# A change to a kernel

A Trainium2 kernel in Tile. Each change is traced through the code before it is run; then its result is given, and at the end why.

## The inputs

From the reference program:

~~~python
D_MODEL = 1024
BATCH = 1
SEQ = 512
DEPTH = 2
DEC_BATCH = 8
DEC_SEQ = 16
PAST_LEN = 1024
CHUNK = 64
GMLP_CHUNK = 128
Q_BLOCK = 128
G_A = 4
DG_A = 64
W_A = G_A * DG_A
H_B = 4
NOPE_DIM = 128
ROPE_DIM = 64
V_DIM = 128
W_B = H_B * V_DIM
Q_LORA = 384
KV_LORA = 256
ROPE_THETA = 10000.0
MLA_SCALE = (NOPE_DIM + ROPE_DIM) ** -0.5
H_C = 4
D_C = 64
W_C = H_C * D_C
SB_SCALE = D_C ** -0.5
MIX_WIDTH = W_A + W_B + W_C
W_IN_COLS = 2 * W_A + Q_LORA + KV_LORA + ROPE_DIM + 3 * W_C
D_FF = 4 * D_MODEL
ALPHA = (2 * DEPTH) ** 0.25
BETA = (8 * DEPTH) ** -0.25
EPS = 1e-5
kernel_name = 'hybrid_gmlp_mla_stickbreak_stream_step'
_drawn_inputs = setup_inputs
def setup_inputs(seed: int = 0) -> dict:
    key = jax.random.key(seed)
    ks = jax.random.split(key, 26)
    def nrm(k, shape, scale=1.0):
        return jax.random.normal(k, shape, jnp.float32) * scale
    return {
        'x_prompt': nrm(ks[0], (BATCH, SEQ, D_MODEL)),
        'x_sample': nrm(ks[1], (DEC_BATCH, DEC_SEQ, D_MODEL)),
        'cache_mla_ckv': nrm(ks[2], (DEPTH, DEC_BATCH, PAST_LEN, KV_LORA)),
        'cache_mla_krope': nrm(ks[3], (DEPTH, DEC_BATCH, PAST_LEN, ROPE_DIM)),
        'cache_sb_k': nrm(ks[4], (DEPTH, DEC_BATCH, PAST_LEN, H_C, D_C)),
        'cache_sb_v': nrm(ks[5], (DEPTH, DEC_BATCH, PAST_LEN, H_C, D_C)),
        'w_in': nrm(ks[6], (DEPTH, D_MODEL, W_IN_COLS), D_MODEL ** -0.5),
        'w_s': nrm(ks[7], (DEPTH, G_A, GMLP_CHUNK, GMLP_CHUNK), GMLP_CHUNK ** -0.5),
        'b_s': 1.0 + nrm(ks[8], (DEPTH, G_A, GMLP_CHUNK), 0.1),
        'g_cq': 1.0 + nrm(ks[9], (DEPTH, Q_LORA), 0.1),
        'g_ckv': 1.0 + nrm(ks[10], (DEPTH, KV_LORA), 0.1),
        'w_uq': nrm(ks[11], (DEPTH, Q_LORA, H_B, NOPE_DIM + ROPE_DIM), Q_LORA ** -0.5),
        'w_uk': nrm(ks[12], (DEPTH, H_B, KV_LORA, NOPE_DIM), KV_LORA ** -0.5),
        'w_uv': nrm(ks[13], (DEPTH, H_B, KV_LORA, V_DIM), KV_LORA ** -0.5),
        'g_mix': 1.0 + nrm(ks[14], (DEPTH, MIX_WIDTH), 0.1),
        'w_out': nrm(ks[15], (DEPTH, MIX_WIDTH, D_MODEL), MIX_WIDTH ** -0.5 * BETA),
        'ln1_g': 1.0 + nrm(ks[16], (DEPTH, D_MODEL), 0.1),
        'ln1_b': nrm(ks[17], (DEPTH, D_MODEL), 0.02),
        'w_up': nrm(ks[18], (DEPTH, D_MODEL, D_FF), D_MODEL ** -0.5 * BETA),
        'b_up': nrm(ks[19], (DEPTH, D_FF), 0.02),
        'w_down': nrm(ks[20], (DEPTH, D_FF, D_MODEL), D_FF ** -0.5 * BETA),
        'b_down': nrm(ks[21], (DEPTH, D_MODEL), 0.02),
        'ln2_g': 1.0 + nrm(ks[22], (DEPTH, D_MODEL), 0.1),
        'ln2_b': nrm(ks[23], (DEPTH, D_MODEL), 0.02),
    }
def setup_inputs(seed=0):
    import zlib
    import numpy as np
    out = dict(_drawn_inputs(seed))
    spreads = {}
    factors = {'b_s': 3.055, 'b_up': 7.567}
    for name, (base, spread) in spreads.items():
        noise = np.random.default_rng([zlib.crc32(name.encode()), seed]).standard_normal(out[name].shape)
        drawn = base * np.exp(spread * noise) if base else spread * noise
        out[name] = __import__('jax').numpy.asarray(drawn.astype(out[name].dtype))
    for name, factor in factors.items():
        out[name] = (out[name] * factor).astype(out[name].dtype)
    return out
~~~

## The kernel

This version passes the check below. Parts that the changes do not touch are left out, as marked.

~~~python
import math
from contextlib import ExitStack
from functools import partial
import concourse.bass as bass
import concourse.tile as tile
from concourse import mybir
from concourse._compat import with_exitstack
F32 = mybir.dt.float32
F32R = mybir.dt.float32r
BF16 = mybir.dt.bfloat16
AF = mybir.ActivationFunctionType
ALU = mybir.AluOpType
# ... lines 13 to 16 left out
D = 1024
# ... lines 18 to 22 left out
ROPE = 64
QL = 384
KL = 256
# ... lines 26 to 29 left out
SB_SCALE = 64 ** -0.5
GK0 = 2.0 * math.sqrt(2.0 / math.pi)
# ... lines 32 to 42 stand in the diff
    def __init__(self):
        self.free = dict(pe=0.0, act=0.0, dve=0.0, pool=0.0)
        self.done, self.read, self.slots = {}, {}, {}
        self.pe = self.t = 0.0
    def add(self, key, cost, out, ins):
# ... lines 48 to 59 left out
    def bank(self, tag, bufs):
        names = self.slots.get(tag, [])
        return self.read.get(names[-bufs], 0.0) if len(names) >= bufs else 0.0
# ... lines 63 to 102 left out
def weave(nc, pace, lead, fill, rate, now):
    credit, live, ready = 0.0, {"P": lead, "S": fill}, {"P": 0.0, "S": 0.0}
    while live:
        want = ["S", "P"] if credit > 0 else ["P", "S"]
        want = [k for k in want if k in live]
# ... lines 108 to 113 stand in the diff
        except StopIteration:
            del live[k]
# ... lines 116 to 119 left out
        credit = max(-CL, min(CL, credit + (c * rate[now["P"]] if k == "P" else -c)))
# ... lines 121 to 129 left out
):
# ... lines 131 to 136 left out
    rawp = ecx(tc.tile_pool(name="raw", bufs=1))
    wp = ecx(tc.tile_pool(name="w8", bufs=4))
    xp = ecx(tc.tile_pool(name="xy", bufs=1))
# ... lines 140 to 145 left out
        return p.tile([128, 1024], F32, tag="raw", name="raw" + by, bufs=n)
# ... lines 147 to 151 left out
    ident = r32(identr)
    xy = xp.tile([128, 5, D], F32, name="xy")
    def x_in(t):
        return x_sample.rearrange("b s d -> (b s) d") if t == 0 else x_prompt[0, (t - 1) * 128:t * 128]
    for t in range(5):
        ld.dma_start(xy[:, t], x_in(t))
    mhalf = cp.tile([128, 4, 4], F32, name="mhalf")
    dve.memset(mhalf, -0.5)
    xscr = drp.tile([128, 5, D], F32, name="xscr")
# ... lines 161 to 167 stand in the diff
        while flag not in flags:
            yield None
    def bank(tag):
        t = ps.tile([128, 512], F32, tag=tag, name=tag, bufs=BUFS[tag])
        pace.new_bank(tag, t.tensor.name, BUFS[tag])
        return t
    def at(tag, *xs):
        return max([pace.bank(tag, BUFS[tag])] + [x if isinstance(x, float) else ready(x) for x in xs])
    def pool_of(name, side=None):
        return tc.tile_pool(name=name, bufs=1, reuse_waits="tile", **({"side": side} if side else {}))
    def tr(out, in_):
        pe.transpose(out, in_, ident)
    def trr(out, in_):
        pe.transpose(out.bitcast(F32R), in_, identr)
    def sub(out, a, b, eng=None):
        (eng or dve).tensor_tensor(out, a, r32(b), ALU.subtract)
    def split(hi, lo, src, lo_eng=None):
        act.copy(hi, src)
        sub(lo, src, hi, lo_eng)
    def mm3(out, ah, al, bh, bl, start, stop):
        pe.matmul(out, ah, bh, start=start, stop=False)
        pe.matmul(out, ah, bl, start=False, stop=False)
        pe.matmul(out, al, bh, start=False, stop=stop)
    def load_w(src, a, n, wpool=None, tag="w8", bufs=4, by="P"):
        raw = stage(by)
        rv = raw[:, : a * n].rearrange("p (a n) -> p a n", n=n)
        ld.dma_start(rv, src)
        w = (wpool or wp).tile([128, 2, 1024], F32R, tag=tag, name=tag, bufs=bufs)
        hi = w[:, 0, : a * n].rearrange("p (a n) -> p a n", n=n)
        lo = w[:, 1, : a * n].rearrange("p (a n) -> p a n", n=n)
        split(hi, lo, rv)
        return hi, lo
    def rstd_of(ss, k, n):
        t = sm.tile([128, 4], F32, tag="rs1", name="rs1")
        pool.tensor_scalar(t[:, :n], ss, k, EPS, ALU.mult, ALU.add)
# ... lines 203 to 205 left out
    def bcast(src, n, p=None, tag="gain", bufs=1):
        t = p.tile([128, n], F32, tag=tag, name=tag, bufs=bufs) if p else stage("S")[:, :n]
        ld.dma_start(t, src.partition_broadcast(128))
        return t
# ... lines 210 to 213 left out
    def mask_of(pl, i, by):
        m = pl.tile([128, 128], F32R, name="mask")
        raw = stage(by)[:, :128]
        ld.dma_start(raw, c_mask[:, i])
        act.copy(m, raw)
        return m
    junk = cp.tile([128, 512], BF16, name="junk")
    def rms_to(out, src, g, n):
        ss = sm.tile([128, 1], F32, tag="ss", name="ss")
        act.activation(junk[:, :n], src, AF.Square, accum_out=ss)
        r = rstd_of(ss, 1.0 / n, 1)
        dve.scalar_tensor_tensor(out, src, r[:, 0:1], g, ALU.mult, ALU.mult)
# ... lines 226 to 241 left out
    def rope_apply(out, src, rope, t, pl, nh):
        t1 = pl.tile([128, nh, 64], F32, tag="rp1", name="rp1")
        t2 = pl.tile([128, nh, 64], F32, tag="rp2", name="rp2")
        cc = rope[:, 0, t].unsqueeze(1).to_broadcast([128, nh, 64])
# ... lines 246 to 258 left out
        act.activation(a, a, AF.Exp, scale=-1.0)
# ... lines 260 to 268 left out
    def store_new(l, t, o):
        ld.dma_start(tok(o_ckvp, o_ckvs, l, t, "s c -> s c", "b s c -> (b s) c"), o[:, :KL])
        ld.dma_start(tok(o_krp, o_krs, l, t, "s c -> s c", "b s c -> (b s) c"), o[:, KL:KL + ROPE])
    def store_kv(l, t, i, o):
        op, os = ((o_kp, o_ks), (o_vp, o_vs))[i]
        ld.dma_start(tok(op, os, l, t, "s h d -> s (h d)", "b s h d -> (b s) (h d)"), o)
    def latent_to(o, pa, g, rope, t, pl):
        rms_to(o[:, :KL], pa[:, :KL], g, KL)
        rope_apply(o[:, KL:KL + ROPE].unsqueeze(1), pa[:, KL:].unsqueeze(1), rope, t, pl, 1)
    def load_wq(l, a, *where):
        src = w_uq[l].rearrange("(k p) h d -> p k (h d)", p=128)[:, :, a * 384:(a + 1) * 384]
        us = [load_w(src[:, s0:s1], s1 - s0, 384, *where) for s0, s1 in ((0, 2), (2, 3))]
        return [(us[k // 2][0][:, k % 2], us[k // 2][1][:, k % 2]) for k in range(3)]
    def y_rows(i):
        r = (0, 768, 256, 512)[i]
        return slice(r, r + 256)
    def gm_weights(l, pl, v, tag):
        wsn = stage("P")[:, :512].rearrange("p (g c) -> p g c", g=4)
        wsT = pl.tile([128, 2, 4, 128], F32R, tag="wsT", name="wsT")
        bsc = pl.tile([128, 4], F32, tag="bsc", name="bsc")
        if v == 0:
            ld.dma_start(wsn, w_s[l].rearrange("g i j -> i g j"))
            ld.dma_start(bsc, b_s[l].rearrange("g i -> i g"))
            pool.memset(r32(wsT[64:128, :, :, 0:64]), 0.0)
# ... lines 293 to 299 left out
        pt = bank(tag)
        for g in range(4):
            tr(pt[:, g * 128:(g + 1) * 128], wsn[:, g])
        pv = pt.rearrange("p (g c) -> p g c", c=128)
# ... lines 304 to 309 left out
    def gm_group(l, t0, nt, ws, gmx, pl, tag):
        wsT, bsc = ws
        ts = slice(t0, t0 + nt)
# ... lines 313 to 346 left out
    def p_layer(l):
        tiles = (1, 2, 3, 4, 0) if l else (0, 1, 2, 3, 4)
# ... lines 349 to 358 left out
        def project(c0, n):
            units = list(units_of(c0, n, "P"))
            for t in tiles:
# ... lines 362 to 364 left out
                    accumulate(pa[:, :n], t, *u)
                yield t, pa[:, :n]
# ... lines 367 to 373 stand in the diff
                    accumulate(pas[t][:, :n], t, k0, k1, wh, wl)
                    if k1 == 8:
                        yield t, pas[t][:, :n]
        now["P"] = f"in{l}"
        xin_cm = pool_of(f"xin{l}", "left")
        xin = xin_cm.__enter__()
        XT = xin.tile([128, 2, 8, 512], F32R, name="xT")
        xS = xin.tile([128, 2, 8, 128], F32R, name="xS")
# ... lines 382 to 394 left out
        for t, pa in project(O_CQ, QL):
# ... lines 396 to 408 left out
        for t, pa in project(O_CKV, KL + ROPE):
# ... lines 410 to 417 left out
        def dense():
# ... lines 419 to 436 left out
            def gmlp():
                gmx = bcast(g_mix[l, 0:256], 256, den, "gmxa")
                act.activation(xy[:, :, 0:512], xy[:, :, 0:512], AF.Gelu_apprx_tanh)
                with tc.high_priority():
                    tc.keep_in_program_order(act.preload_act_table_set("natural_log_exp_and_others"))
                for v, groups in ((1, ((0, 1),)), (0, ((1, 2), (3, 2)))):
                    ws = yield from gm_weights(l, den, v, "acc")
                    for t0, nt in groups:
                        yield from gm_group(l, t0, nt, ws, gmx, den, "acc")
# ... lines 446 to 456 stand in the diff
        om_cm = pool_of(f"om{l}", "left")
        om = om_cm.__enter__()
        XT = om.tile([128, 2, 8, 512], F32R, name="yT")
        bup = om.tile([128, FF // 128], F32, name="bup")
        ld.dma_start(bup, b_up[l].rearrange("(f p) -> p f", p=128))
        g1, b1, bd = (bcast(x[l], D, om, "hT", 4) for x in (ln1_g, ln1_b, b_down))
        def cols(t):
            return slice((t - 1) * 128, t * 128)
# ... lines 465 to 508 left out
        ws = [wup(0), wup(1)]
# ... lines 510 to 552 left out
        om_cm.__exit__(None, None, None)
    def load_wkv(l, a, mp):
        raw = stage("P")
        for i, src in enumerate((w_uk, w_uv)):
            for k in range(2):
                ld.dma_start(raw.rearrange("p (i k h n) -> p i k h n", i=2, k=2, h=2)[:, i, k],
                             src[l, 2 * a:2 * a + 2, k * 128:(k + 1) * 128].rearrange("h p n -> p h n"))
        w = mp.tile([128, 2, 1024], F32R, tag="wkv", name="wkv")
        split(w[:, 0], w[:, 1], raw)
        return w.rearrange("p e (i k c) -> p e i k c", i=2, k=2)
    def lane_pmla(l):
        mp_cm = pool_of(f"pmla{l}", "left")
        mp = mp_cm.__enter__()
        krT = mp.tile([128, 2, 512], F32R, name="krT")
        rope, mask = rope_of(mp, 1, 4), mask_of(mp, 1, "P")
        gmx = bcast(g_mix[l, 256:768], 512, mp, "gmxb")
        W, KN, VM, CQ, CK, QR, QT, QX, PP = {}, {}, {}, {}, {}, {}, {}, {}, {}
        def q_tr(a, tp):
            if tp == 0:
                W[a] = load_wq(l, a), load_wkv(l, a, mp)
            cT = CQ[a, tp] = mp.tile([128, 2, 3, 256], F32R, tag="cqT", name="cqT")
            cq = stage("P")[:, :2 * QL].rearrange("p (t c) -> p t c", t=2)
            ld.dma_start(cq, cqd[:, 2 * tp + 1:2 * tp + 3])
# ... lines 576 to 582 left out
        def k_tr(a, tp):
# ... lines 584 to 586 left out
            if a == 0:
                kd = mp.tile([128, 2, 2, 2, 64], F32R, tag="d2", name="kd2")
# ... lines 589 to 596 left out
            if a == 0:
                yield at("acc", kd)
                pt = bank("acc")
                for i in range(4):
                    trr(pt[:, i * 128:(i + 1) * 128], kd[:, i // 2, i % 2].rearrange("p a d -> p (a d)"))
                act.copy(krT[:, :, tp * 256:(tp + 1) * 256].rearrange("p i (t c) -> p i t c", t=2),
                         pt.rearrange("p (t i c) -> p i t c", t=2, i=2))
        def k_mm(a, tp):
            cT = CK.pop((a, tp))
# ... lines 606 to 612 stand in the diff
                c = slice(h * 128, (h + 1) * 128)
                for k in range(2):
                    mm3(pa[:, h * 256:(h + 1) * 256], w[:, 0, 0, k, c], w[:, 1, 0, k, c], cT[:, 0, k], cT[:, 1, k], k == 0, k == 1)
            c = slice(tp * 256, (tp + 1) * 256)
            split(KN[a][:, 0, :, c], KN[a][:, 1, :, c], pa.rearrange("p (h c) -> p h c", h=2))
            yield at("acc")
            pa = bank("acc")
            for i in range(2):
# ... lines 621 to 627 stand in the diff
            pa = bank("acc")
            for i in range(2):
                c = slice(i * 128, (i + 1) * 128)
                o = pa[:, i * 128:(i + 1) * 128].rearrange("p (h d) -> p h d", h=2)
                for k in range(3):
                    wh, wl = (x.rearrange("p (h d) -> p h d", h=2)[:, :, NOPE:] for x in wq[k])
                    mm3(o, cT[:, 0, k, c], cT[:, 1, k, c], wh, wl, k == 0, k == 2)
            qr = mp.tile([128, 4, 64], F32, tag="qr", name="qr")
# ... lines 636 to 638 left out
            for i in range(2):
                hs = slice(2 * i, 2 * i + 2)
                cc = rope[:, 0, t + i].unsqueeze(1).to_broadcast([128, 2, 64])
# ... lines 642 to 646 left out
            qd = QR[a, tp] = mp.tile([128, 4, 2, 64], F32R, tag="d2", name="qd1")
            split(qd[:, :, 0], qd[:, :, 1], qr)
        def q_nope(a, tp):
            cT, wq = CQ.pop((a, tp)), W[a][0]
# ... lines 651 to 656 left out
            qT = QT[a, tp] = mp.tile([128, 2, 2, 256], F32R, tag="qT", name="qT", bufs=2)
            split(qT[:, 0], qT[:, 1], pa.rearrange("p (h c) -> p h c", h=2))
        def q_x(a, tp):
            qd = QR.pop((a, tp))
            qrT = QX[a, tp] = mp.tile([128, 4, 128], F32R, tag="qrT", name="qrT", bufs=2)
            yield at("acc", qd)
            pt = bank("acc")
            for i in range(4):
                trr(pt[:, i * 128:(i + 1) * 128], qd[:, i].rearrange("p a d -> p (a d)"))
            act.copy(qrT, pt.rearrange("p (h c) -> p h c", c=128))
        def heads(qt):
            return ((0, 1),) if qt < 2 else ((0,), (1,))
        def s_st(a, qt):
            nk = (qt + 1) * 128
            qT, qrT, knT = QT[a, qt // 2], QX[a, qt // 2], KN[a]
            c = slice((qt % 2) * 128, (qt % 2) * 128 + 128)
            lr = mp.tile([128, 2], F32, tag="lr", name="lr", bufs=3)
            pp = []
            for hs in heads(qt):
                yield at("acc", qT, qrT, knT)
                s_ = bank("acc")
                n = len(hs)
                for g, h in enumerate(hs):
                    o = s_[:, g * nk:(g + 1) * nk]
                    mm3(o, qT[:, 0, h, c], qT[:, 1, h, c], knT[:, 0, h, :nk], knT[:, 1, h, :nk], True, False)
                    for i in range(2):
                        pe.matmul(o, qrT[:, 2 * (qt % 2) + h], krT[:, i, :nk], start=False, stop=False)
                    pe.matmul(o[:, nk - 128:], identr, mask, start=False, stop=True)
                p = mp.tile([128, 512], F32, tag="p", name="p", bufs=4)
                m = mp.tile([128, 2], F32, tag="m", name="m", bufs=2)
                dve.tensor_reduce(m[:, :n], s_[:, :n * nk].rearrange("p (g c) -> p g c", g=n), AX.X, ALU.max)
                dve.tensor_scalar(m[:, :n], m[:, :n], -MLA_SCALE, None, ALU.mult)
                for g, h in enumerate(hs):
                    o = slice(g * nk, (g + 1) * nk)
                    act.activation(p[:, o], s_[:, o], AF.Exp, bias=m[:, g:g + 1], scale=MLA_SCALE, accum_out=lr[:, h:h + 1])
                pp.append(p)
            dve.reciprocal(lr, lr)
            PP[a, qt] = pp, lr
        late = []
        def p_st(a, qt):
            nk = (qt + 1) * 128
            pp, r = PP.pop((a, qt))
            for j, (p, hs) in enumerate(zip(pp, heads(qt))):
                n = len(hs) * nk
                yield at("acc", p)
                pt = bank("acc")
                for i in range(n // 128):
                    tr(pt[:, i * 128:(i + 1) * 128], p[:, i * 128:(i + 1) * 128])
                pT = mp.tile([128, 2, 512], F32R, tag="pT", name="pT", bufs=2)
                split(pT[:, 0, :n], pT[:, 1, :n], pt[:, :n])
                late.append(partial(p_v, a, qt, j, hs, pT, r))
                if len(late) > 1:
                    yield from late.pop(0)()
        pys = {}
        def p_v(a, qt, j, hs, pT, r):
            t = qt + 1
            nk = (qt + 1) * 128
            vM = VM[a]
            yield at("acc", pT, vM)
            if j == 0:
# ... lines 717 to 730 stand in the diff
        rest = [(k_mm, 0), (q_nope, 0), (q_x, 0), (q_tr, 1), (k_tr, 1), (s_st, 0), (q_rope, 1), (s_st, 1), (k_mm, 1),
                (p_st, 0), (q_nope, 1), (q_x, 1), (p_st, 1), (s_st, 2), (s_st, 3)]
        last = [(p_st, 2), (p_st, 3)]
        order = [(f, 0, i) for f, i in first + rest]
        order += [x for f, g in zip(first, last + [None]) for x in ((f[0], 1, f[1]),) + (((g[0], 0, g[1]),) if g else ())]
        order += [(f, 1, i) for f, i in rest + last]
        for f, a, i in order:
            if f is k_mm and i == 0:
                while late:
                    yield from late.pop(0)()
            yield from f(a, i)
# ... lines 742 to 754 stand in the diff
        def prep_q(qt):
# ... lines 756 to 794 stand in the diff
            n = ng * (qt + 1)
            w = W.pop(u)
            yield at(tt, w)
# ... lines 798 to 804 stand in the diff
            wT = WT.pop(u)
            yield at(yt_ if h0 == 0 else "none", wT)
            if h0 == 0:
                pys[qt] = bank(yt_)
            py = pys[qt]
            for g in range(ng):
# ... lines 811 to 830 stand in the diff
        made = 1
        for u in range(nu + 2):
            if u < nu:
                while units[u][0] >= made:
# ... lines 835 to 837 left out
                if made < 4 and units[min(u + 2, nu - 1)][0] >= made:
                    yield from preps[made - 1]
# ... lines 840 to 851 stand in the diff
        pa = bank(tag)
        for k in range(3):
            mm3(pa[:, :384], cT[:, 0, k], cT[:, 1, k], wq[k][0], wq[k][1], k == 0, k == 2)
        pv = pa[:, :384].rearrange("p (h d) -> p h d", d=192)
        qn = pl.tile([128, 2, 128], F32, tag="qn", name="qn")
        act.copy(qn, pv[:, :, 0:128])
        rope_apply(qr, pv[:, :, 128:192], rope, 0, pl, 2)
        yield at(ttag, qn)
        pt = bank(ttag)
# ... lines 861 to 863 left out
    def s_prep(l, prep, ql):
        qlT, qrS, cnT, cnh, krN = ql
        qT0 = prep.tile([128, 2, 2, 2, 128], F32R, name="qT0")
        qr0 = prep.tile([128, 4, 64], F32, name="qr0")
        cT = prep.tile([128, 2, 3, 128], F32R, tag="kT3", name="cqT")
        ring["S"] = prep, RAW["prep"]
        rope = rope_of(prep, 0, 1)
        cq0 = prep.tile([128, QL], F32, name="cq0")
        ld.dma_start(cq0, cqd[:, 0])
        ck0 = prep.tile([128, KL + ROPE], F32, name="ck0")
        ld.dma_start(ck0, ckd[:, 0])
        yield at("sC")
        pt = bank("sC")
        for k in range(3):
            tr(pt[:, k * 128:(k + 1) * 128], cq0[:, k * 128:(k + 1) * 128])
        split(cT[:, 0], cT[:, 1], pt[:, :384].rearrange("p (k c) -> p k c", c=128))
        for a in range(2):
            wq = load_wq(l, a, prep, "wS", 2, "S")
            yield from queries(prep, cT, wq, rope, qT0[:, a], qr0[:, 2 * a:2 * a + 2], "sC", "sC")
        wuT = prep.tile([128, 2, 4, 256], F32R, tag="xS", name="wuT")
        raw = stage("S")
        rv = raw.rearrange("p (k h n) -> p k h n", k=2, h=4)
        for k in range(2):
            ld.dma_start(rv[:, k], w_uk[l].rearrange("h (k p) n -> p k h n", p=128)[:, k])
        for g in range(2):
            yield at("sC")
            pt = bank("sC")
            for i in range(4):
                h, k = 2 * g + i // 2, i % 2
                tr(pt[:, i * 128:(i + 1) * 128], rv[:, k, h])
            split(wuT[:, 0, 2 * g:2 * g + 2], wuT[:, 1, 2 * g:2 * g + 2], pt.rearrange("p (h c) -> p h c", c=256))
        qd = prep.tile([128, 2, 4, 2, 64], F32R, name="qd")
        for i in range(2):
            split(qd[:, 0, :, i], qd[:, 1, :, i], qr0)
        for i in range(2):
            yield at("sC", qd)
            pt = bank("sC")
            for h in range(4):
                trr(pt[:, h * 128:(h + 1) * 128], qd[:, i, h].rearrange("p a d -> p (a d)"))
            act.copy(qrS[:, :, i], pt.rearrange("p (h b q) -> p b h q", h=4, b=NB))
        for ct in range(2):
            yield at("sC", wuT, qT0)
            pa = bank("sC")
            c = slice(ct * 128, (ct + 1) * 128)
            for h in range(4):
                mm3(pa[:, h * 128:(h + 1) * 128], wuT[:, 0, h, c], wuT[:, 1, h, c], qT0[:, h // 2, 0, h % 2],
                    qT0[:, h // 2, 1, h % 2], True, True)
            split(qlT[:, ct, :, 0], qlT[:, ct, :, 1], pa.rearrange("p (h b q) -> p b h q", h=4, b=NB))
        kd = prep.tile([128, 2, 64], F32R, name="kd")
        split(kd[:, 0], kd[:, 1], ck0[:, KL:])
        yield at("sC", ck0)
        pt = bank("sC")
        for k in range(2):
            tr(pt[:, k * 128:(k + 1) * 128], ck0[:, k * 128:(k + 1) * 128])
        split(cnT[:, 0], cnT[:, 1], pt[:, :256].rearrange("p (k c) -> p k c", c=128))
        split(cnh[:, 0], cnh[:, 1], ck0[:, :KL])
        yield at("sC", kd)
        pt = bank("sC")
        trr(pt[:, :128], kd.rearrange("p a d -> p (a d)"))
        act.copy(krN, pt[:, :128])
    def cache_T(pl, rv):
        c4 = pl.tile([128, 2, 2, 256], F32R, tag="cT", name="cT", bufs=2)
        pt = bank("sC")
        for ct in range(2):
            for i in range(2):
                tr(pt[:, (2 * ct + i) * 128:(2 * ct + i + 1) * 128], rv[:, i, ct * 128:(ct + 1) * 128])
        pv = pt.rearrange("p (a c) -> p a c", a=2)
# ... lines 931 to 933 left out
        return pl.tile([128, 512], F32, tag="raw" + which, name="raw" + which, bufs=n)
# ... lines 935 to 942 left out
    def weights_T(pl, p):
        pTs = pl.tile([128, 9, 2, 2, 64], F32R, tag="pTs", name="pTs")
        for c0 in range(0, 9, 4):
# ... lines 946 to 948 left out
            for i in range(n):
                tr(pt[:, i * 128:(i + 1) * 128], p[:, (c0 + i) * 128:(c0 + i + 1) * 128])
            split(pTs[:, c0:c0 + n, :, 0], pTs[:, c0:c0 + n, :, 1],
                  pt[:, :n * 128].rearrange("p (i j c) -> p i j c", j=2, c=64))
# ... lines 953 to 958 stand in the diff
                pe.matmul(o, q[ct], c4[:, 0, ct], start=(ct == 0), stop=False)
                pe.matmul(o, q[ct], c4[:, 1, ct], start=False, stop=(ct == 1 and kr is None))
            if kr is not None:
                pe.matmul(o, q[2], kr[:, 256 * hf:256 * hf + 256], start=False, stop=True)
            if hf:
                fold_to(s2[64 * j:64 * j + 64, 512 * c:512 * c + 512], s_, 512, pl)
        def fresh(j, q, s_):
# ... lines 966 to 971 left out
        for j in range(2):
            q = q_of(j)
            for c in range(2):
                kr = None
                if kr_of:
                    turned = kr_of(j, c)
                s_ = None
                for hf in range(2):
                    yield at("sC")
                    c4 = cache_T(pl, load_cache(pl, src(j, c)[:, 2 * hf:2 * hf + 2], "K", n))
                    if late:
                        yield at("none", late[0].args[4])
                        late.pop(0)()
# ... lines 985 to 992 stand in the diff
        yield at("none", late[0].args[4])
        late.pop()()
        dve.tensor_tensor(s2[:, 1024:], s2[:, 1024:], msk, ALU.add)
    def sample_values(pl, pTs, src, new, done, n):
        o = pl.tile([128, 256], F32, tag="o", name="o")
        late = []
        def block(po, w, c, hf, v):
# ... lines 1000 to 1007 left out
        for j in range(2):
            po = None
            w = [pTs[:, kt, j].rearrange("p a c -> p (a c)") for kt in range(9)]
            for c in range(2):
                for hf in range(2):
                    rv = load_cache(pl, src(j, c)[:, 2 * hf:2 * hf + 2], "V", n)
                    v = pl.tile([128, 2, 2, 256], F32R, tag="cN", name="cN", bufs=2)
                    dve.tensor_copy(v[:, 0], rv)
                    sub(v[:, 1], rv, v[:, 0], pool)
                    while late:
# ... lines 1018 to 1025 stand in the diff
            yield ready(late[0].args[-1])
            late.pop(0)()
# ... lines 1028 to 1035 left out
    def lane_smla(l, ql):
        qlT, qrS, cnT, cnh, krN = ql
# ... lines 1038 to 1045 left out
        def front(pr):
            s2 = st[pr] = smp.tile([128, 1152], F32, tag="s2", name="s2", bufs=2)
            def kr_of(j, c):
                krs = smp.tile([128, 4, ROPE], F32, tag="krs", name="krs")
                ld.dma_start(krs, cache_mla_krope[l, 2 * pr + j, 512 * c:512 * c + 512].rearrange("(p k) d -> p k d", k=4))
                kd = smp.tile([128, 4, 2, ROPE], F32R, tag="kds", name="kds")
# ... lines 1052 to 1064 left out
        def mid(pr):
            lr = smp.tile([128, 1], F32, tag="lr", name="lr", bufs=2)
# ... lines 1067 to 1096 left out
        gmx = bcast(g_mix[l, 256:768], 512, smp, "rawV", KV["smla"][1])
        yield at("sC", ols, wuv[1])
        py = bank("sC")
# ... lines 1100 to 1106 left out
    def lane_ssb(l):
        sp_cm = pool_of(f"ssb{l}", "right")
        sp = sp_cm.__enter__()
# ... lines 1110 to 1116 left out
        pt = bank("sC")
        for k in range(2):
            tr(pt[:, k * 128:(k + 1) * 128], cs[:, k * 128:(k + 1) * 128])
        for k in range(2):
            for hf in range(2):
                p_ = slice(64 * hf, 64 * hf + 64)
# ... lines 1123 to 1128 left out
        pt = bank("sC")
# ... lines 1130 to 1147 left out
        def back(pr):
            pTs = yield from weights_T(sp, st.pop(pr))
            def done(o):
# ... lines 1151 to 1154 left out
                pv = pf[:, :256].rearrange("p (c j h q) -> p c j h q", c=2, j=2, h=4)
                for ct in range(2):
                    for hf in range(2):
                        p_ = slice(64 * hf, 64 * hf + 64)
# ... lines 1159 to 1162 left out
        pt = bank("sC")
# ... lines 1164 to 1168 left out
    def s_layer(l):
# ... lines 1170 to 1177 left out
        prep = prep_cm.__enter__()
# ... lines 1179 to 1187 left out
    def s_out_mlp(l):
# ... lines 1189 to 1193 left out
        yT = so.tile([128, 2, 8, 128], F32R, tag="xS", name="yTS")
# ... lines 1195 to 1199 left out
        for c in range(2):
            yield at("sC")
            pa = bank("sC")
            for i in range(4):
                wh, wl = load(w_out[l, y_rows(i), c * 512:(c + 1) * 512])
                yield ready(wl, yT)
                for k in (2 * i, 2 * i + 1):
                    mm3(pa, yT[:, 0, k], yT[:, 1, k], wh[:, k % 2], wl[:, k % 2], k == 0, k == 7)
            xs = xy[:, 0, c * 512:(c + 1) * 512]
            dve.scalar_tensor_tensor(xs, xs, ALPHA, pa, ALU.mult, ALU.add)
        layer_norm(xy[:, 0], bcast(ln1_g[l], D), bcast(ln1_b[l], D))
        now["S"] = f"mlp{l}"
        xT = so.tile([128, 2, 8, 128], F32R, tag="xS", name="x1TS")
        yield at("sC", pace.t)
# ... lines 1214 to 1221 stand in the diff
            for f in range(4):
                src = w_down[l, (f0 + f) * 128:(f0 + f + 1) * 128].rearrange("p (a c) -> p a c", a=1)
                wh, wl = load_w(src, 1, 1024, so, "wS", 3, "S")
                yield ready(wl, ht)
                for hf in range(2):
                    o = slice(hf * 512, (hf + 1) * 512)
                    mm3(down[hf], ht[:, 0, f], ht[:, 1, f], wh[:, 0, o], wl[:, 0, o], f0 + f == 0, f0 + f == 31)
# ... lines 1229 to 1252 left out
        for hf in range(2):
# ... lines 1254 to 1269 left out
def _constants():
    import numpy as np
    neg = np.float32(-1e30)
    ident = np.eye(128, dtype=np.float32)
# ... lines 1274 to 1283 left out
    mask = np.zeros((128, 2, 128), np.float32)
# ... lines 1285 to 1287 left out
    same = x[None, :] // QS == 6 + p[:, None] // 64
# ... lines 1289 to 1292 left out
def kernel(**inputs):
# ... lines 1294 to 1302 left out
    for name, a in given.items():
        arrays[f"in_{name}_dram"] = a
        args.append(nc.dram_tensor(f"in_{name}_dram", a.shape, _mybir.dt.from_np(a.dtype), kind="ExternalInput").ap())
    for i, shape in enumerate(_OUTS):
        args.append(nc.dram_tensor(f"out_{i}_dram", shape, F32, kind="ExternalOutput").ap())
# ... lines 1308 to 1311 left out
~~~

## The check

Each version is built for the chip and then run in the instruction-level simulator with its race detector on. The run must end, and the outputs must be finite and agree with the reference within bounds. A version can fail by a data race, a semaphore race, a deadlock, NaN or inf, wrong values, a read of memory that it has not written, or a refusal by the build. The simulator fills memory that was never written with NaN and refuses most reads of bytes that still belong to an earlier tile. Tile gives a tile its slot at its first write; tiles of one tag take their slots in the order in which the code first writes them, while other ready work may be reordered; a deadlock over slots is found when the kernel is built.

## Change 1, to the kernel above

~~~diff
--- before.py
+++ after.py
@@ -32,11 +32,13 @@
 GK1 = GK0 * 0.044715
 O_U, O_V, O_CQ, O_CKV, O_C = 0, 256, 512, 896, 1216
 RATE = {"in0": 0.4, "pm0": 1.0, "psb0": 1.0, "out0": 0.5, "mlp0": 0.4, "in1": 0.4, "pm1": 1.0, "psb1": 1.0, "out1": 0.5, "mlp1": 0.4}
-WM = 1.0, 0.8
+WM = 1.0, 1.2
 CL = 6.0
 KV = {"smla": (2, 2), "ssb": (3, 3)}
 RAW = {"P": 3, "den": 3, "prep": 3, "so": 4}
 FW = 3.0
+def _mark(nc, name):
+    pass
 def r32(ap):
     return ap.bitcast(F32)
 class Pace:
@@ -108,6 +110,7 @@
         able = [k for k in want if ready[k] is not None and ready[k] <= pace.free["pe"]]
         some = [k for k in want if ready[k] is not None]
         k = able[0] if able else min(some, key=lambda k: ready[k]) if some else want[0]
+        _mark(nc, f"{k}:{now[k]}")
         p0 = pace.pe
         try:
             ready[k] = next(live[k])
@@ -161,7 +164,7 @@
     cqd = drp.tile([128, 5, QL], F32, name="cqd")
     ckd = drp.tile([128, 5, KL + ROPE], F32, name="ckd")
     ccd = drp.tile([128, 5, 768], F32, name="ccd")
-    BUFS = {"none": 1, "acc": 3, "sC": 5}
+    BUFS = {"none": 1, "acc": 3, "sC": 3, "x": 2}
     now = {"P": "in0", "S": "start0"}
     flags = set()
     def wait(flag):
@@ -367,7 +370,7 @@
         def stream(c0, n):
             pas = {}
             for k0, k1, wh, wl in units_of(c0, n, "S"):
-                for t, tag in zip(tiles, ("sC", "sC", "sC", "sC", "sC")):
+                for t, tag in zip(tiles, ("sC", "sC", "sC", "x", "x")):
                     yield at(tag if k0 == 0 else "none", wl), None
                     if k0 == 0:
                         pas[t] = bank(tag)
@@ -446,11 +449,15 @@
             yield from lanes(pace, (chunks(), 30.0), (gmlp(), 6.0))
             den_cm.__exit__(None, None, None)
         now["P"] = f"pm{l}"
+        sbs_cm = pool_of(f"sbs{l}", "left")
+        sbs = sbs_cm.__enter__()
+        sbg, sbm = bcast(g_mix[l, 768:1024], 256, sbs, "gmxc"), mask_of(sbs, 0, "P")
         yield from lanes(pace, (lane_pmla(l), WM[0]), (dense(), WM[1]))
-        xin_cm.__exit__(None, None, None)
         flags.add(f"mix{l}")
         now["P"] = f"psb{l}"
-        yield from lane_psb(l, "acc", "acc", "acc")
+        yield from lane_psb(l, (XT, xS, sbg, sbm), "x", "acc", "acc")
+        sbs_cm.__exit__(None, None, None)
+        xin_cm.__exit__(None, None, None)
         now["P"] = f"out{l}"
         yield from p_out_mlp(l)
     def p_out_mlp(l):
@@ -606,7 +613,7 @@
             w = W[a][1]
             if tp == 0:
                 KN[a] = mp.tile([128, 2, 2, 512], F32R, tag="knT", name="knT")
-                VM[a] = mp.tile([128, 2, 4, 256], F32R, tag="vM", name="vM")
+                VM[a] = mp.tile([128, 4, 2, 2, 128], F32R, tag="vM", name="vM")
             yield at("acc", cT, w)
             pa = bank("acc")
             for h in range(2):
@@ -621,7 +628,8 @@
                 c = slice(i * 128, (i + 1) * 128)
                 for k in range(2):
                     mm3(pa[:, i * 256:(i + 1) * 256], cT[:, 0, k, c], cT[:, 1, k, c], w[:, 0, 1, k], w[:, 1, 1, k], k == 0, k == 1)
-            split(VM[a][:, 0, 2 * tp:2 * tp + 2], VM[a][:, 1, 2 * tp:2 * tp + 2], pa.rearrange("p (t c) -> p t c", t=2))
+            ts = slice(2 * tp, 2 * tp + 2)
+            split(VM[a][:, ts, :, 0], VM[a][:, ts, :, 1], pa.rearrange("p (t h d) -> p t h d", t=2, h=2))
         def q_rope(a, tp):
             cT, wq = CQ[a, tp], W[a][0]
             yield at("acc", cT, wq[2][1])
@@ -717,14 +725,14 @@
                 pys[a] = bank("acc")
             py = pys[a]
             for g, h in enumerate(hs):
-                d = slice(h * 128, (h + 1) * 128)
                 for i in range(qt + 1):
                     b = slice(g * nk + i * 128, g * nk + (i + 1) * 128)
-                    mm3(py[:, d], pT[:, 0, b], pT[:, 1, b], vM[:, 0, i, d], vM[:, 1, i, d], i == 0, i == qt)
+                    pe.matmul(py[:, h * 256:(h + 1) * 256], pT[:, 0, b], vM[:, i, h].rearrange("p e d -> p (e d)"), start=(i == 0), stop=False)
+                    pe.matmul(py[:, h * 256:h * 256 + 128], pT[:, 1, b], vM[:, i, h, 0], start=False, stop=(i == qt))
+                yh = xy[:, t, 512 + 256 * a + 128 * h:640 + 256 * a + 128 * h]
+                act.activation(yh, py[:, h * 256 + 128:h * 256 + 256], AF.Copy, scale=r[:, h:h + 1])
+                dve.scalar_tensor_tensor(yh, py[:, h * 256:h * 256 + 128], r[:, h:h + 1], yh, ALU.mult, ALU.add)
             if hs[-1] == 1:
-                dve.tensor_tensor(xy[:, t, 512 + 256 * a:768 + 256 * a].rearrange("p (h d) -> p h d", h=2),
-                                  py[:, :256].rearrange("p (h d) -> p h d", h=2),
-                                  r.unsqueeze(2).to_broadcast([128, 2, 128]), ALU.mult)
                 if a == 1:
                     rms_to(xy[:, t, 512:1024], xy[:, t, 512:1024], gmx, 512)
         first = [(q_tr, 0), (k_tr, 0), (q_rope, 0)]
@@ -742,13 +750,21 @@
         while late:
             yield from late.pop(0)()
         mp_cm.__exit__(None, None, None)
-    def lane_psb(l, zt, tt, yt_):
+    def lane_psb(l, room, zt, tt, yt_):
+        XT, xS, gmx, mask = room
+        kT = XT[:, 0, 0:4].rearrange("p (e k) c -> p e k c", e=2)
+        qP = [XT[:, 0, i:i + 2].rearrange("p e (k f c) -> p e k f c", k=2, f=2) for i in (4, 6)]
+        for x in qP:
+            for hf in range(2):
+                pool.memset(r32(x[64 * hf:64 * hf + 64, :, :, 1 - hf]), 0.0)
+        vS = XT[:, 1, 0:4].rearrange("p q (h e d) -> p q h e d", h=4, e=2)
+        wTs = [XT[:, 1, i:i + 2] for i in (4, 6)]
         sp_cm = pool_of(f"sbp{l}", "left")
         sp = sp_cm.__enter__()
-        gmx = bcast(g_mix[l, 768:1024], 256, sp, "gmxc")
-        mask = mask_of(sp, 0, "P")
-        kS = sp.tile([128, 4, 512], F32R, name="kS")
-        vS = sp.tile([128, 2, 4, 256], F32R, name="vS")
+        ws, aa = ([r32(xS[:, e]).rearrange("p (i k) c -> p i (k c)", i=2)[:, i] for i in range(2)] for e in range(2))
+        ws += [sp.tile([128, 512], F32, name="w") for _ in range(2)]
+        aa += [sp.tile([128, 512], F32, name="a") for _ in range(2)]
+        wTs += [sp.tile([128, 2, 512], F32R, name="wT") for _ in range(1)]
         qTs, pys = {}, {}
         units = [(0, 0, 4), (1, 0, 2), (1, 2, 2)] + [(qt, h, 1) for qt in (2, 3) for h in range(4)]
         W, WT = {}, {}
@@ -756,39 +772,30 @@
             s = slice(qt * 128, (qt + 1) * 128)
             cc = stage("P")[:, :768]
             ld.dma_start(cc, ccd[:, qt + 1])
-            kn = sp.tile([128, 4, 2, 64], F32R, tag="kn", name="kn")
-            split(kn[:, :, 0], kn[:, :, 1], cc[:, 256:512].rearrange("p (h d) -> p h d", d=64))
-            split(vS[:, 0, qt], vS[:, 1, qt], cc[:, 512:768])
-            qn = sp.tile([128, 2, 4, 2, 64], F32R, tag="qn", name="qn")
-            qv = cc[:, 0:256].rearrange("p (h d) -> p h d", d=64)
-            for i in range(2):
-                act.activation(qn[:, 0, :, i], qv, AF.Copy, scale=SB_SCALE)
-                dve.scalar_tensor_tensor(qn[:, 1, :, i], qv, SB_SCALE, r32(qn[:, 0, :, i]), ALU.mult, ALU.subtract)
-            yield at(tt, kn)
+            yield at(tt)
             pt = bank(tt)
-            for h in range(4):
-                trr(pt[:, h * 128:(h + 1) * 128], kn[:, h].rearrange("p a d -> p (a d)"))
-            act.copy(kS[:, :, s], pt.rearrange("p (h c) -> p h c", c=128))
-            qT = qTs[qt] = sp.tile([128, 2, 4, 128], F32R, tag="qT", name="qT", bufs=2)
-            for i in range(2):
-                yield at(tt, qn)
-                pt = bank(tt)
-                for h in range(4):
-                    trr(pt[:, h * 128:(h + 1) * 128], qn[:, i, h].rearrange("p a d -> p (a d)"))
-                act.copy(qT[:, i], pt.rearrange("p (h c) -> p h c", c=128))
+            for k in range(4):
+                tr(pt[:, k * 128:(k + 1) * 128], cc[:, k * 128:(k + 1) * 128])
+            pv = pt.rearrange("p (a c) -> p a c", c=128)
+            q = qTs[qt] = qP[qt % 2]
+            for hf in range(2):
+                p_ = slice(64 * hf, 64 * hf + 64)
+                act.activation(q[p_, 0, :, hf], pv[p_, 0:2], AF.Copy, scale=SB_SCALE)
+                dve.scalar_tensor_tensor(q[p_, 1, :, hf], pv[p_, 0:2], SB_SCALE, r32(q[p_, 0, :, hf]), ALU.mult, ALU.subtract)
+            split(kT[:, 0, :, s], kT[:, 1, :, s], pv[:, 2:4])
+            split(vS[:, qt, :, 0], vS[:, qt, :, 1], cc[:, 512:768].rearrange("p (h d) -> p h d", d=64), pool)
         def scores(u):
             qt, h0, ng = units[u]
             nk = (qt + 1) * 128
             qT = qTs[qt]
-            yield at(zt, qT, kS)
+            yield at(zt, qT, kT)
             z = bank(zt)
             for g in range(ng):
                 zz = z[:, g * nk:(g + 1) * nk]
-                pe.matmul(zz, qT[:, 0, h0 + g], kS[:, h0 + g, :nk], start=True, stop=False)
-                pe.matmul(zz, qT[:, 1, h0 + g], kS[:, h0 + g, :nk], start=False, stop=False)
+                k, hf = divmod(h0 + g, 2)
+                mm3(zz, qT[:, 0, k, hf], qT[:, 1, k, hf], kT[:, 0, k, :nk], kT[:, 1, k, :nk], True, False)
                 pe.matmul(zz[:, nk - 128:nk], identr, mask, start=False, stop=True)
-            w = W[u] = sp.tile([128, 512], F32, tag="w", name="w", bufs=3)
-            a = sp.tile([128, 512], F32, tag="a", name="a", bufs=2)
+            w, a = W[u], _ = ws[u % 4], aa[u % 4]
             stick_weights(w[:, :ng * nk], z[:, :ng * nk], a[:, :ng * nk], [(g * nk, nk) for g in range(ng)])
         def transposed(u):
             qt, h0, ng = units[u]
@@ -798,7 +805,7 @@
             pt = bank(tt)
             for i in range(n):
                 tr(pt[:, i * 128:(i + 1) * 128], w[:, i * 128:(i + 1) * 128])
-            wT = WT[u] = sp.tile([128, 2, 512], F32R, tag="wT", name="wT", bufs=2)
+            wT = WT[u] = wTs[u % 3]
             split(wT[:, 0, :n * 128], wT[:, 1, :n * 128], pt[:, :n * 128])
         def values(u):
             qt, h0, ng = units[u]
@@ -811,20 +818,14 @@
                 h = h0 + g
                 for i in range(qt + 1):
                     b = slice((g * (qt + 1) + i) * 128, (g * (qt + 1) + i + 1) * 128)
-                    mm3(py[0:64, h * 128:(h + 1) * 128], vS[:, 0, i, h * 64:(h + 1) * 64],
-                        vS[:, 1, i, h * 64:(h + 1) * 64], wT[:, 0, b], wT[:, 1, b], i == 0, i == qt)
+                    pe.matmul(py[:, h * 128:(h + 1) * 128], wT[:, 0, b], vS[:, i, h].rearrange("p a d -> p (a d)"), start=(i == 0), stop=False)
+                    pe.matmul(py[:, h * 128:h * 128 + 64], wT[:, 1, b], vS[:, i, h, 0], start=False, stop=(i == qt))
             if h0 + ng == 4:
-                yt = sp.tile([64, 512], F32, tag="yt", name="yt")
-                act.copy(yt, py[0:64])
-                ends.append((qt, yt))
-        ends = []
-        def end():
-            qt, yt = ends.pop(0)
-            yield at(tt, yt)
-            pt = bank(tt)
-            for h in range(4):
-                pe.transpose(pt[:, h * 64:(h + 1) * 64], yt[:, h * 128:(h + 1) * 128], ident[0:64, 0:64])
-            rms_to(xy[:, qt + 1, 256:512], pt[:, :256], gmx, 256)
+                pv = py.rearrange("p (h a d) -> p h a d", h=4, a=2)
+                yt = xy[:, qt + 1, 256:512].rearrange("p (h d) -> p h d", d=64)
+                act.copy(yt, pv[:, :, 1])
+                dve.tensor_tensor(yt, pv[:, :, 0], yt, ALU.add)
+                rms_to(xy[:, qt + 1, 256:512], xy[:, qt + 1, 256:512], gmx, 256)
         yield from prep_q(0)
         preps = [prep_q(qt) for qt in range(1, 4)]
         nu = len(units)
@@ -840,12 +841,8 @@
                     made += 1
             if 0 <= u - 1 < nu:
                 yield from transposed(u - 1)
-            if ends:
-                yield from end()
             if 0 <= u - 2 < nu:
                 yield from values(u - 2)
-        while ends:
-            yield from end()
         sp_cm.__exit__(None, None, None)
     def queries(pl, cT, wq, rope, qT, qr, tag, ttag):
         yield at(tag, cT, wq[2][1])
@@ -953,6 +950,7 @@
         return pTs
     def sample_scores(pl, s2, src, q_of, new, msk, n, kr_of=None, kr_new=None):
         late = []
+        acc = "sC" if kr_of else "x"
         def block(j, q, s_, hf, c4, kr, c):
             o = s_[:, 256 * hf:256 * hf + 256]
             for ct in range(2):
@@ -985,8 +983,8 @@
                     if kr_of and not hf:
                         kr = yield from turned()
                     if s_ is None:
-                        yield at("sC")
-                        s_ = bank("sC")
+                        yield at(acc)
+                        s_ = bank(acc)
                     late.append(partial(block, j, q, s_, hf, c4, kr, c))
             yield at("sC")
             fresh(j, q, bank("sC"))
@@ -1018,8 +1016,8 @@
                         yield ready(late[0].args[-1])
                         late.pop(0)()
                     if po is None:
-                        yield at("sC")
-                        po = bank("sC")
+                        yield at("x")
+                        po = bank("x")
                     late.append(partial(block, po, w, c, hf, v))
             late.append(partial(fresh, po, w, j, new))
         while late:
@@ -1214,8 +1212,8 @@
         transpose_x(xy[:, 0], xT[:, 0], xT[:, 1], "sC")
         pool.tensor_scalar(xy[:, 0], xy[:, 0], ALPHA, 0.0, ALU.mult, ALU.add)
         pool.tensor_tensor(xy[:, 0], xy[:, 0], bcast(b_down[l], D), ALU.add)
-        yield at("sC")
-        down = [bank("sC") for _ in range(2)]
+        yield at("x")
+        down = [bank("x") for _ in range(2)]
         hts = []
         def down_mm(f0):
             ht = hts.pop(0)
~~~

### Trace

1. The hunks in the diff's order.
- `WM` goes from 0.8 to 1.2, and `_mark` is an empty function called in `weave`.
- `BUFS` goes from acc 3 + sC 5 to acc 3 + sC 3 + x 2.
- `stream` takes three sC banks and two x banks.
- `p_layer` opens pool `sbs` before `lane_pmla` and closes `xin` after `lane_psb`, which receives `(XT, xS, sbg, sbm)` and z tag `x`.
- `VM` becomes [128, 4, 2, 2, 128], and `p_v` computes two half products in one 256-column matmul.
- `lane_psb` puts kT, qP, vS, two wT, two w and two a into XT and xS. `end()` is removed.
- `sample_scores` (ssb only), `sample_values` and the sample MLP's `down` move to tag x.

2. PSUM total: 3 + 3 + 2 = 8 banks of [128, 512] fp32, which are 2 KiB each. The tag `none` is passed only to `at`; no printed line allocates it. The limit of eight is met exactly. `stream` takes tiles 1 to 5 of `zip` from sC, sC, sC, x, x. Three and two equal the two buffer counts, so all five partial sums can be open together.

3. Layout of XT [128, 2, 8, 512]. `kT` is rows 0:4 of half 0. `qP` is rows 4:6 and 6:8 of half 0. `vS` is rows 0:4 of half 1. The two wT are rows 4:6 and 6:8 of half 1. These are disjoint. xS [128, 2, 8, 128] gives two [128, 512] fp32 views per half, ws from half 0 and aa from half 1, also disjoint.

4. Are the zero halves of q correct? The memset for hf = 0 clears partitions 0:64 at f = 1, and for hf = 1 it clears partitions 64:128 at f = 0. `q[p_, 0, :, hf]` writes only the complementary places. After the transpose of `cc` columns k*128 onward, partition 64*hf + d holds head 2k + hf. `divmod(h0 + g, 2)` gives the same k and hf. A 128-row contraction against `kT[:, 0, k, :nk]` therefore adds zero times the other head's keys. Those keys are finite and written for all columns below nk, because `prep_q` has run for each earlier tile. The lo half of q is cleared by the same memset, since its e dimension is a full slice.

5. Reuse of q: qt 0 and 2 share qP[0], and qt 1 and 3 share qP[1]. Units are 0 | 1, 2 | 3 to 6 | 7 to 10. The lookahead `units[min(u + 2, nu - 1)][0] >= made` prepares qt 2 at u = 1, when only unit 0 used qP[0]. It prepares qt 3 at u = 5, when units 1 and 2 are past. The overwrites follow the readers in the code, so Tile's tracked dependencies order them.

6. Reuse of w, a and wT. `w, a = W[u], _ = ws[u % 4], aa[u % 4]` assigns the pair to both targets, so W[u] is the weight view. In trip u, scores(u), transposed(u-1) and values(u-2) run. Buffer u % 4 is rewritten at u + 4, after its transpose at u + 1. wTs[u % 3] is written in trip u + 1, read in trip u + 2 and rewritten in trip u + 4. No live value is lost.

7. Do the extra tiles have slots? `ws += [sp.tile([128, 512], F32, name="w") for _ in range(2)]` gives two tiles without a tag in a pool with `bufs=1`; `aa` does the same. If both calls fell under one default tag, ws[3] would be first written at u = 3 while ws[2] still has accessors at u = 10. Those wait for z banks behind unit 3, which would be a cycle. The language derives the default tag from the variable name, and no variable receives each tile in a comprehension. No printed line settles what `name` does to the tag. Elsewhere rotating tiles carry an explicit tag besides the name, such as `tag="ss", name="ss"`, and most single-use tiles carry only a name. That is consistent with separate slots but does not prove them. This stays the open risk.

8. Values in psb. `wT[:, 0, b]` is [keys, queries] as stationary operand, and `vS[:, i, h]` flattened is 128 contiguous columns, hi then lo. The first matmul gives w_hi·v_hi and w_hi·v_lo; the second adds w_lo·v_hi to the first 64. Every head opens with i == 0 as start, and its group ends before the next head starts. The Trainium skill's PSUM page says a start clears the bits of the whole bank but no data, so finished heads remain. At the end `act.copy(yt, pv[:, :, 1])` and the DVE add of `pv[:, :, 0]` form the sum with one PSUM input. The result is [query, head, d], which the removed transposes used to produce.

9. pmla values. `VM` is split as [128, 2, 2, 128] for hi and lo, matching `pa` as (t h d). py uses h*256 up to 512 columns, one bank. Head 0 is complete before head 1's start. The act line writes the hi·lo part times r, and the DVE line adds the other part times r. `r` is a [128, 1] fp32 slice, a pointer scale that the ScalarE page allows. For qt >= 2 the two heads arrive in separate calls and `pys[a]` persists. `a == 1` still normalises after both heads of both groups.

10. Engine legality. The pool engine touches XT by memset, and touches `vS` by `split(..., pool)` with source `cc` in SBUF, so no PSUM operand reaches it. The memsets go through `r32`, as `gm_weights` does for its matmul operand. The kT split subtracts on DVE from PSUM with one SBUF input. All are fp32-sized.

11. Could sharing tag x between P and S lock up? `down` holds both x banks through the sample MLP. A z of `lane_psb` traced in between waits for their release. The remaining `down_mm` calls need ht, wS weights and sC banks, none fed by z or by acc. Ready work may pass the waiting z, so down finishes and z follows. `po` and the ssb s_ hold one x bank each time and, once they hold it, depend on their own lane only.

12. sC with three buffers in smla. s_ holds one, while cache_T and `turned()` each use a bank that is read out by copies. The first write of s_ is in the late block, after the next cache_T has written, and the third bank allows that. The omitted lanes take sC banks too, but the printed ones release them by a copy or another read-out.

13. Pools and space. The left order is xin, sbs, then mp or sbp, closed in reverse. psb before held about 51.5 KiB: gain 1, mask 0.5, kS 8, vS 8, kn 2, qn 4, qT 8, w 6, a 4, wT 8, yt 2. Now xin 40, sbs 1.5 and sbp 12 make 53.5. pmla grows by 1.5 KiB. Growth is small and the full total cannot be formed. XT and xS are last read by `dense` and the projections, traced before psb, and tracked dependencies hold the overwrites. `ready` already receives views, such as `wq[2][1]`.

14. Weighing. The numerics, bank counts and reuse distances close. The remaining danger is the untagged pair in step 7, a certain slot deadlock if the name alone made a shared tag; second is space. The counts 2, 2 and 1 fit views plus separate tiles. The riskiest new access is the overwrite of XT by the psb operands, closed by `xin_cm.__exit__` coming after `lane_psb` and by the tracked readers. The forecast is a pass, with moderate confidence.

Verdict before the run: it passes the check (chance of passing: 62 in 100).

### Result

The version deadlocked.

~~~text
DeadlockException: Deadlock detected!
Tile a_2203 (needed by I-2632, InstActivation from kernel.py::87) is waiting for a slot of tag 'a' (without tag= or offset=, a tile's tag is its name) of pool 'sbp0' (bufs=1); all of that tag's slots are held by a_2202.
Tile rawP_3733 (needed by I-3734, InstDMACopy from kernel.py::197) is waiting for a slot of tag 'raw' of pool 'raw' (bufs=3); all of that tag's slots are held by rawP_2779, rawP_3723, rawP_3728.
Tile rawV_3159 (needed by I-3160, InstDMACopy from kernel.py::934) is waiting for a slot of tag 'rawV' (without tag= or offset=, a tile's tag is its name) of pool 'smla0' (bufs=2); all of that tag's slots are held by rawV_3079, rawV_3088.
Tile cN_3081 (needed by I-3082, InstTensorCopy from kernel.py::87) is waiting for a slot of tag 'cN' (without tag= or offset=, a tile's tag is its name) of pool 'smla0' (bufs=2); all of that tag's slots are held by cN_2983, cN_3000.
Tile rawK_3520 (needed by I-3521, InstDMACopy from kernel.py::934) is waiting for a slot of tag 'rawK' (without tag= or offset=, a tile's tag is its name) of pool 'smla0' (bufs=2); all of that tag's slots are held by rawK_3456, rawK_3494.
Tile krs_3621 (needed by I-3622, InstDMACopy from kernel.py::1048) is waiting for a slot of tag 'krs' (without tag= or offset=, a tile's tag is its name) of pool 'smla0' (bufs=1); all of that tag's slots are held by krs_3509.
Tile kds_3511 (needed by I-3512, InstTensorCopy from kernel.py::87) is waiting for a slot of tag 'kds' (without tag= or offset=, a tile's tag is its name) of pool 'smla0' (bufs=1); all of that tag's slots are held by kds_3453.
If the tiles on a line above must be live at the same time, raise bufs= for their tag or give some of them another tag.
  line 1306, in kernel: with _tile.TileContext(nc, schedule_with_timeline_sim=True) as tc:
~~~

## Trying a fix

Step 7 found this fault: `a_2202` and `a_2203` are the two `aa` tiles, both under tag `a` of pool `sbp0` with `bufs=1`. The `ws` comprehension repeats the slip under tag `w`. Each pair lives together and needs two slots.

~~~diff
--- before.py
+++ after.py
@@ -763,6 +763,6 @@
         sp = sp_cm.__enter__()
         ws, aa = ([r32(xS[:, e]).rearrange("p (i k) c -> p i (k c)", i=2)[:, i] for i in range(2)] for e in range(2))
-        ws += [sp.tile([128, 512], F32, name="w") for _ in range(2)]
-        aa += [sp.tile([128, 512], F32, name="a") for _ in range(2)]
+        ws += [sp.tile([128, 512], F32, name="w", bufs=2) for _ in range(2)]
+        aa += [sp.tile([128, 512], F32, name="a", bufs=2) for _ in range(2)]
         wTs += [sp.tile([128, 2, 512], F32R, name="wT") for _ in range(1)]
         qTs, pys = {}, {}
~~~

With two slots for `w` and two for `a`, each of the four tiles keeps its own slot until its last use, and unit 3 can start. The single `wT` tile needs no change. The pool `sbp0` grows by 4 KiB per partition to the 12 KiB that step 13 counted, less than the `pmla0` tiles printed. The remaining risk is a second deadlock over the shared `x` banks, or a wrong value that this one hid. Chance of passing: 80 in 100.

The patched version was refused by the build.

~~~text
DOES NOT COMPILE: [INTERNAL_ERROR] [NCC_INLA001] Unhandled exception with message: === BIR verification failed ===
Reason: Instruction output is consumed by FP32r matmult I-184 but is not rounded to FP32r
Instruction: I-2305
Opcode: Activation
Instruction Source: (Activation: I-2305)Source Kernel "kernel:"File "kernel.py",line 87
Output index: 0
Argument AP:
Access Pattern: [[2048,128],[1,512]]
Offset: 1024
Memory Location: {xS_97}@SB<0,117376>(128x8192)#Internal DebugInfo: <xS_97||[128, 2, 8, 128]>
[cut]
~~~

### A second try, on top of the first

The first fault is gone: no deadlock is reported, and a build rule that it hid now shows. Activation I-2305 writes `xS_97` at offset 1024 in rows of 2048 elements, the start of `xS[:, 1]`. That is `aa[0]`, an fp32 view made by `r32(xS[:, e])` in `lane_psb`. Matmul I-184 consumes `xS` as FP32r, and the verifier demands that the activation round its output. The view of `xS[:, 0]` used for `ws` has the same fault. Writing them as FP32r would round stick weights that `split` must see in full. A repair needs plain fp32 tiles for `w` and `a`. The third `wT`, which `split` writes as FP32r, can move from `sp` into `xS[:, 0]` and make room. The zero memsets follow `gm_weights`.

~~~diff
--- before.py
+++ after.py
@@ -762,8 +762,7 @@
         sp_cm = pool_of(f"sbp{l}", "left")
         sp = sp_cm.__enter__()
-        ws, aa = ([r32(xS[:, e]).rearrange("p (i k) c -> p i (k c)", i=2)[:, i] for i in range(2)] for e in range(2))
-        ws += [sp.tile([128, 512], F32, name="w", bufs=2) for _ in range(2)]
-        aa += [sp.tile([128, 512], F32, name="a", bufs=2) for _ in range(2)]
-        wTs += [sp.tile([128, 2, 512], F32R, name="wT") for _ in range(1)]
+        ws = [sp.tile([128, 512], F32, name="w", bufs=3) for _ in range(3)]
+        aa = [sp.tile([128, 512], F32, name="a", bufs=3) for _ in range(3)]
+        wTs += [xS[:, 0].rearrange("p (i k) c -> p i (k c)", i=2)]
         qTs, pys = {}, {}
         units = [(0, 0, 4), (1, 0, 2), (1, 2, 2)] + [(qt, h, 1) for qt in (2, 3) for h in range(4)]
@@ -796,5 +795,5 @@
                 mm3(zz, qT[:, 0, k, hf], qT[:, 1, k, hf], kT[:, 0, k, :nk], kT[:, 1, k, :nk], True, False)
                 pe.matmul(zz[:, nk - 128:nk], identr, mask, start=False, stop=True)
-            w, a = W[u], _ = ws[u % 4], aa[u % 4]
+            w, a = W[u], _ = ws[u % 3], aa[u % 3]
             stick_weights(w[:, :ng * nk], z[:, :ng * nk], a[:, :ng * nk], [(g * nk, nk) for g in range(ng)])
         def transposed(u):
~~~

Every fp32 work buffer now has plain fp32 storage, and `xS` receives only the rounded outputs of `split`. Three `w` and three `a` tiles take 12 KiB, the same as the 4 + 4 + 4 before, so the space total stands. Buffer u % 3 is rewritten at u + 3, after its transpose in trip u + 1. The risk is another write to `XT` that the verifier rejects, such as the memsets, or a fault visible only when run. Chance of passing: 80 in 100.

The patched version passed the check.

Both faults were refusals by the build, and the build now accepts the kernel; the simulator then runs it and the outputs agree. The patched version was not run on a chip. The patch cures them. It gives up placing the `w` and `a` scratch in `xS` and the rotation of four, now three; `xS[:, 1]` holds nothing in `lane_psb`. The lines that fill `xS` for the projections are left out, so the printed code shows the forecast's "`xS` receives only the rounded outputs of `split`" for `lane_psb` only. The build named only the write through `aa[0]`; that `ws` in `xS[:, 0]` had the same fault is inferred.

## Why change 1 failed

The deciding rule is printed in the first message: without `tag=` or `offset=`, a tile's tag is its name. `aa[2]` and `aa[3]` thus shared one slot, and `aa[2]` serves units 2, 6 and 10 of the eleven, while unit 3 already has to write `aa[3]`. Unit 10 needs the q and keys of `prep_q(3)`, whose acc bank comes in code order behind the one of `transposed(3)`, and that one cannot be written while unit 3 waits, so the wait closes on itself. Before the change each unit drew a fresh tile under `tag="a"` with `bufs=2`, released after its own unit.

The build stated a second rule once the deadlock was gone: an instruction's output that an FP32r matmul consumes must be rounded to FP32r. The verifier tied the `a` view to a matmul on the same memory, although `r32` made the view fp32. Before the change `w` and `a` were plain F32 tiles of their own, which protected them.

On a chip. The build stops while the instructions are being ordered, so no program exists and nothing reaches a chip.

The trace in hindsight. Step 7 went wrong. It named the wait of `ws[3]` for `ws[2]`, called it a cycle, and then left it as an open risk under a forecast of a pass. The ground was that other name-only tiles are "consistent with separate slots". Single tiles such as `name="mask"` or `name="kd"` test nothing.

The warning was in the diff: the replaced tiles rotated under explicit tags, `w` with three buffers and `a` with two, while the new ones keep one name, no tag and one buffer, yet must all live across the unit loop. Step 14 then counted "2, 2 and 1" as support for separate slots, which is circular.

Step 10 missed the second fault. It asked whether the engines may reach the operands and closed with "All are fp32-sized", but never asked whether fp32 results may be written into memory that FP32r matmuls read. Its precedent, the memset in `gm_weights`, writes zeros and does not cover the activation output.

Step 13's 12 KiB for sbp rests on the assumption of step 7; with shared tags it is 2 + 2 + 4 = 8 KiB, and the psb total 49.5 KiB instead of 53.5. The patched version takes the full 12 KiB and passes, so the space fault ranked second did not appear.

To carry over. When a change replaces rotating tiles with a list of long-lived tiles made in one comprehension, check that each has its own tag or that `bufs` covers them all; without `tag=` or `offset=`, an equal `name` means a shared tag. If the first tile is still used after the second's first write, follow that wait round before closing it. When scratch moves into a tile that FP32r matmuls read, check also that computed results written there are rounded to FP32r. A view as fp32 did not lift that rule for the activation here, while the zero memsets through `r32` passed.
